# A change to a kernel

A Trainium2 kernel in raw Bass. Each change is traced through the code before it is run; then its result is given, and at the end why.

## The inputs

From the reference program:

~~~python
D_MODEL = 1024
BATCH = 1
SEQ = 512
DEPTH = 2
GRID_W = 64
CHUNK = 128
Q_BLOCK = 128
N_HEADS = 8
N_KV_HEADS = 2
HEAD_DIM = 64
GQA_GROUP = N_HEADS // N_KV_HEADS
ATTN_WIDTH = N_HEADS * HEAD_DIM
KV_WIDTH = N_KV_HEADS * HEAD_DIM
SG_HEADS = 8
SG_HEAD_DIM = 64
SG_WIDTH = SG_HEADS * SG_HEAD_DIM
MIX_WIDTH = ATTN_WIDTH + SG_WIDTH
IN_WIDTH = ATTN_WIDTH + 2 * KV_WIDTH + 2 * SG_WIDTH
D_FF = 2816
CONV_W = 3
ROPE_THETA = 10000.0
EPS = 1e-6
MIX_WIDTH_2 = D_MODEL
ATTN_HEAD_DIM = 64
ATTN_WIDTH_2 = MIX_WIDTH_2 // 4
ATTN_HEADS = ATTN_WIDTH_2 // ATTN_HEAD_DIM
DILATED_PATTERNS = ((128, 1), (512, 4), (2048, 16))
CONV_CH = MIX_WIDTH_2 // 4
CONV_WIDTH = 31
GDN_HEAD_DIM = 128
GDN_WIDTH = MIX_WIDTH_2 - ATTN_WIDTH_2 - CONV_CH
GDN_HEADS = GDN_WIDTH // GDN_HEAD_DIM
GDN_CONV_WIDTH = 4
GDN_CHUNK = 64
FFN_HIDDEN = ((8 * D_MODEL + 3 * 256 - 1) // (3 * 256)) * 256
IN_WIDTH_2 = sum(IN_SPLIT_SIZES)
RMS_EPS = 1e-6
LN_EPS = 1e-5
L2_EPS = 1e-6
def setup_inputs(seed=0):
    out = dict(first_inputs(seed))
    for name, value in second_inputs(seed + 1).items():
        if name != "x":
            out[name + "_2"] = value
    return out
def setup_inputs(seed=0):
    import zlib
    import numpy as np
    out = dict(_drawn_inputs(seed))
    spreads = {}
    factors = {}
    for name, (base, spread) in spreads.items():
        noise = np.random.default_rng([zlib.crc32(name.encode()), seed]).standard_normal(out[name].shape)
        drawn = base * np.exp(spread * noise) if base else spread * noise
        out[name] = jnp.asarray(drawn.astype(out[name].dtype))
    for name, factor in factors.items():
        out[name] = (out[name] * factor).astype(out[name].dtype)
    return out
~~~

## The kernel

This version passes the check below. Parts that the changes do not touch are left out, as marked.

~~~python
import math
from contextlib import ExitStack
import concourse.bass as bass
from concourse import mybir
P = 128
F32 = mybir.dt.float32
F32R = mybir.dt.float32r
BF16 = mybir.dt.bfloat16
ALU = mybir.AluOpType
ACT = mybir.ActivationFunctionType
AX = mybir.AxisListType.X
ds = bass.ds
class Signal:
    def __init__(self, sem, per=1, base=0):
        self.sem, self.per, self.base = sem, per, base
    def at(self, layer, i):
        return layer * self.per + (i + (self.base + 1))
class Order:
    def __init__(self, eng, sem, begun):
        self.eng, self.sem, self.n, self.last, self.begun = eng, sem, 0, None, begun
# ... lines 21 to 24 left out
    def told(self, ins, signal, layer, i):
        ins.then_inc(signal.sem, 1)
        self.last = (signal.sem, signal.at(layer, i))
# ... lines 28 to 30 left out
    def wait_alone(self, sem, value, own=None):
# ... lines 32 to 42 left out
def network(nc, D, out, stop=None):
    SEQ, DM = D["x"].shape[1:]
    DEPTH = D["w_in"].shape[0]
    KD = DM // P
    TB = SEQ // P
# ... lines 48 to 60 left out
    NF = FF // P
# ... lines 62 to 64 left out
    PAIRS_IN, PAIRS_O, PAIRS_UP, PAIRS_DOWN = N_IN // 2, KD // 2, HALF, KD // 2
# ... lines 66 to 72 left out
    GT = D["gdn_short_conv_2"].shape[1]
# ... lines 74 to 77 left out
    NC, NA, NG = CC // P, AH // 2, 3 * GH
# ... lines 79 to 83 left out
    OFF_UP2 = [OFF_O2 + PAIRS_O + hf * (PAIRS_UP + PAIRS_DOWN) for hf in range(2)]
    OFF_DOWN2 = [o + PAIRS_UP for o in OFF_UP2]
    PAIRS2 = OFF_DOWN2[1] + PAIRS_DOWN
    BASE2 = DEPTH * PAIRS1
    PAIRS = BASE2 + DEPTH * PAIRS2
    D_DW, D_BIAS = 0, CT * NC
    D_LNG, D_LNB = D_BIAS + NC, D_BIAS + 2 * NC
    D_SC = D_BIAS + 3 * NC
    D_ON = D_SC + GT * NG
    N_PD = D_ON + 1
    with ExitStack() as ctx:
        def sb(name, shape, dt=F32, on=ctx):
            return on.enter_context(nc.sbuf_tensor(name, shape, dt))
        def sem(name, per=1):
            return Signal(ctx.enter_context(nc.semaphore(name)), per)
        def again(signal, per):
            return Signal(signal.sem, per, DEPTH * signal.per)
        ps = ctx.enter_context(nc.psum_tensor("ps", [P, 8, SEQ], F32))
        ACC, STAT, ROT, TRN = (0, 1), (2, 3), (4, 5), (6, 7)
        x = sb("x_sb", [P, KD, SEQ])
        h_hi, h_lo = sb("h_hi", [P, KD, SEQ], F32R), sb("h_lo", [P, KD, SEQ], F32R)
# ... lines 105 to 108 left out
        ssq = sb("ssq", [P, SEQ])
        sqt = sb("sqt", [P, 2, SEQ])
        lnt = sb("lnt", [P, SEQ])
        ident = sb("ident", [P, P])
        ones = sb("ones", [P, P])
        blk = sb("blk", [P, P])
        negones = sb("negones", [P, P], F32R)
        eps = sb("eps", [P, 2])
        GENS = 4 * DEPTH + 1
        gains = sb("gains", [P, GENS * KD + 2 * DEPTH * KD])
        pa = sb("pa", [P, DEPTH, 14])
        pb = sb("pb", [P, DEPTH, 2 * 2 * NF])
        pc = sb("pc", [P, DEPTH, 2 * 2 * NF])
# ... lines 122 to 132 stand in the diff
        w_loaded = [sem(f"w_loaded{s}") for s in range(2)]
        w_hi_ready = sem("w_hi_ready")
        w_lo_ready = sem("w_lo_ready")
        unit_done = sem("unit_done")
        acc_free = sem("acc_free")
        sq_ready, ssq_done = sem("sq_ready", KD), sem("ssq_done", KD)
        hhi_ready, h_ready = sem("hhi_ready", KD), sem("h_ready", KD)
# ... lines 140 to 209 left out
        def gain(i):
            return gains[:, i:i + 1] if isinstance(i, int) else gains[:, ds(i, 1)]
# ... lines 212 to 214 left out
        with ExitStack() as on:
            xs = sb("xs", [P, TB, DM], on=on)
            rows = sb("rows", [P, 9, P], on=on)
        N_GAINS = GENS * KD + 2 * DEPTH * KD
        ROWS = [N_GAINS] + [14, 4 * NF, 4 * NF, N_PD] * DEPTH
        COLS = [gains[:]] + [t[:, l, :] for l in range(DEPTH) for t in (pa, pb, pc, pd)]
        N_ROWS = len(ROWS)
        with ExitStack() as on:
# ... lines 223 to 243 left out
            rope = sb("rope", [P, 2, SEQ], on=on)
            perm = sb("perm", [P, P], on=on)
# ... lines 246 to 290 left out
        lt, p1, mrs2, msq2 = eg, dm, kb, sqt
# ... lines 292 to 294 left out
        state = ypad[:, 1, 0:GH * P].rearrange("p (h d) -> p h d", d=P)
        states = (state, *(t.rearrange("p (h d) -> p h d", d=P) for t in (mrs2[:, 1, :], eg[:, 0, :])))
        decayed = mrs2[:, 0, :].rearrange("p (h d) -> p h d", d=P)
        og = xT
# ... lines 299 to 308 stand in the diff
                        g = (b * DEPTH + l) * 2 + i
                        yield rows[g * KD:(g + 1) * KD, 0, :], by_rows(D[name][l])
# ... lines 311 to 316 stand in the diff
                        yield rows[i:i + 1, a, r * HD:(r + 1) * HD], D[name][l:l + 1, :]
                yield rows[2:2 + NS, a, :], by_rows(D["sg_norm_g"][l].rearrange("h d -> (h d)"))
                yield rows[2 + NS:2 + NS + NQ, a, :], by_rows(D["attn_out_g"][l])
                yield rows[2 + NS + NQ:2 + 2 * NS + NQ, a, :], by_rows(D["sg_out_g"][l])
                yield rows[0:2 * NF, a + 1, :], by_rows(D["conv_w"][l, 0])
                yield rows[2 * NF:4 * NF, a + 1, :], by_rows(D["conv_w"][l, 1])
                yield rows[0:2 * NF, a + 2, :], by_rows(D["conv_w"][l, 2])
                yield rows[2 * NF:4 * NF, a + 2, :], by_rows(D["conv_b"][l])
                yield rows[D_DW:D_BIAS, a + 3, :], by_rows(D["conv_dw_2"][l].rearrange("t c -> (t c)"))
                for at, name in ((D_BIAS, "conv_dw_bias_2"), (D_LNG, "conv_norm_gain_2"), (D_LNB, "conv_norm_bias_2")):
                    yield rows[at:at + NC, a + 3, :], by_rows(D[name][l])
                yield rows[D_SC:D_ON, a + 3, :], by_rows(D["gdn_short_conv_2"][l].rearrange("t c -> (t c)"))
# ... lines 329 to 335 stand in the diff
            return wv[name][ds(layer, 1), :, k0:k0 + kt, ds(col, P)].rearrange("l p k n -> p (l k) n")
        def plan1(layer):
            yield 0, 1, KD, lambda j, s: weight("w_in", layer, 0, KD, j * 2 * P + (NQ + 1 - s) * P)
            for at, tile0 in ((1, 0), (1 + NQ // 2, NQ + 2 + NS), (1 + NQ // 2 + NS // 2, NQ + 2)):
                yield at, 2, KD, lambda j, s, t=tile0: weight("w_in", layer, 0, KD, j * 2 * P + (t + s) * P)
            yield OFF_O, PAIRS_O, KD, lambda j, s: weight("w_o", layer, 0, KD, j * 2 * P + s * P)
            for hf in range(2):
                yield OFF_UP[hf], PAIRS_UP, KD, lambda j, s, hf=hf: weight(
                    "w_up", layer, 0, KD, j * P + (s * NF + hf * HALF) * P)
                yield OFF_DOWN[hf], PAIRS_DOWN, HALF, lambda j, s, hf=hf: weight(
                    "w_down", layer, hf * HALF, HALF, j * 2 * P + s * P)
        mixed = [t[:, i, :] for t, n in ((ya, NA), (yc, NC), (og, GH)) for i in range(n)]
        def plan2(layer):
            yield 0, NA, KD, lambda j, s: weight("w_in_2", layer, 0, KD, j * 2 * P + s * P)
            yield NA, NC, KD, lambda j, s: weight("w_in_2", layer, 0, KD, j * 2 * P + (3 * NA + s) * P)
            yield NA + NC, NA // 2, KD, lambda j, s: weight("w_in_2", layer, 0, KD, j * 2 * P + (2 * NA + s) * P)
            rest = NA + NC + NA // 2
            yield rest, PAIRS_IN2 - rest, KD, lambda j, s: weight("w_in_2", layer, 0, KD, j * 2 * P + (2 * rest + s) * P)
            yield OFF_O2, PAIRS_O, KD, lambda j, s: weight("w_out_2", layer, 0, KD, j * 2 * P + s * P)
            for hf in range(2):
                yield OFF_UP2[hf], PAIRS_UP, KD, lambda j, s, hf=hf: weight(
                    ("w_gate_2", "w_up_2")[s], layer, 0, KD, j * P + hf * HALF * P)
                yield OFF_DOWN2[hf], PAIRS_DOWN, HALF, lambda j, s, hf=hf: weight(
                    "w_down_2", layer, hf * HALF, HALF, j * 2 * P + s * P)
        block = ctx.enter_context(nc.Block())
        @block.sync
        def _(sp):
            def load(v, s, kt, src):
# ... lines 364 to 379 stand in the diff
                        with sp.Fori(j0, j1) as j:
                            for s in range(2):
                                load(BASE2 + L * PAIRS2 + off + j, s, kt, src(j, s))
                    if off == 0:
                        pairs(0, n)
                        sp.wait_ge(consts_made.sem, 1)
                        sp.wait_ge(rstd_ready.sem, rstd_ready.at(L * 2 + 2 * DEPTH, 0))
                        sp.dma_start(wab[:], D["w_in_2"].rearrange("l (k p) n -> l p k n", p=P)[ds(L, 1), :, :, N_IN2 * P:N_IN2 * P + 2 * GH]
# ... lines 388 to 393 left out
            for n0, n1 in STORES:
                sp.wait_ge(out_kept.sem, n1)
                sp.dma_start(out[0].rearrange("(t p) d -> p t d", p=P)[:, :, n0 * P:n1 * P],
                             xs[:, :, n0 * P:n1 * P]).then_inc(out_stored.sem, 16)
            sp.wait_ge(out_stored.sem, len(STORES) * 16)
            for s in range(2):
# ... lines 400 to 405 stand in the diff
            pool.dma_start(lev[:], D["c_lev"].rearrange("a p n -> p a n")).then_inc(c2_cast.sem, 16)
            pool.dma_start(rope2[:], D["c_rope2"].rearrange("a p n -> p a n")).then_inc(c2_loaded.sem, 16)
            pool.dma_start(perm2[:], D["c_perm2"]).then_inc(c2_loaded.sem, 16)
            pool.dma_start(tri[:], D["c_tri"]).then_inc(c2_loaded.sem, 16)
            def post_low(p, i):
# ... lines 411 to 413 left out
                nc.gpsimd.tensor_tensor(h_lo[:, n, :], pad[i % 2][:, 0:SEQ], h_hi[:, n, :].bitcast(F32),
                                        ALU.subtract).then_inc(plo_pool.sem, 1)
            def post_square_sum(p, n):
# ... lines 417 to 419 left out
                nc.gpsimd.tensor_tensor(ssq[:], sqt[:, 0, :] if n == 1 else ssq[:], sqt[:, n % 2, :], ALU.add)\
# ... lines 421 to 430 left out
            for L in range(DEPTH):
# ... lines 432 to 460 left out
        def _(pe):
            pe.sem_inc(unit_done.sem, 2)
            def unit(v, s, kt, rhs_hi, rhs_lo, wait_rhs):
# ... lines 464 to 466 left out
                pe.wait_ge(acc_free.sem, v * 2 + (s + 1))
# ... lines 468 to 471 left out
                pe.wait_ge(w_lo_ready.sem, v * 2 + (s + 3))
# ... lines 473 to 478 left out
            def first_pair(v, rhs_hi, rhs_lo, wait_rhs, early, late, before, early_low=False):
                def product(k, s, w, r, start=False, stop=False):
                    return pe.matmul(ps[:, ACC[s], :], w[s][:, k, :], r[:, k, :], start=start, stop=stop)
                def high(k, s):
                    product(k, s, whi, rhs_hi, start=k == early[0])
                    product(k, s, whi, rhs_lo)
                pe.wait_ge(w_hi_ready.sem, v * 2 + 1)
                pe.wait_ge(w_lo_ready.sem, v * 2 + 3)
                pe.wait_ge(acc_free.sem, v * 2 + 1)
                for k in early:
                    wait_rhs(k, 0)
                    high(k, 0)
                    product(k, 0, wlo, rhs_hi)
                pe.wait_ge(w_hi_ready.sem, v * 2 + 2)
                pe.wait_ge(acc_free.sem, v * 2 + 2)
                for k in early:
                    high(k, 1)
                low_left = [*early, *late]
                if early_low:
                    pe.wait_ge(w_lo_ready.sem, v * 2 + 4)
                    for k in early:
                        product(k, 1, wlo, rhs_hi)
                    low_left = late
                for k in late:
                    if k == before[0]:
                        before[1]()
                    wait_rhs(k, 0)
                    high(k, 0)
                    mm = product(k, 0, wlo, rhs_hi, stop=k == late[-1])
                    if k == late[-1]:
                        mm.then_inc(unit_done.sem, 1)
                    high(k, 1)
                pe.wait_ge(w_lo_ready.sem, v * 2 + 4)
                for k in low_left:
                    mm = product(k, 1, wlo, rhs_hi, stop=k == low_left[-1])
                mm.then_inc(unit_done.sem, 1)
# ... lines 515 to 531 stand in the diff
                            mm = product(k, s, wlo, rhs_hi, stop=s == 0 and k == KD - 1)
                        if s == 0 and k == KD - 1:
                            mm.then_inc(unit_done.sem, 1)
                for k in range(KD - 3, KD):
                    mm = product(k, 1, wlo, rhs_hi, stop=k == KD - 1)
                mm.then_inc(unit_done.sem, 1)
            def post_norm_sum(p):
                pe.wait_ge(pssq_done.sem, pssq_done.at(p, KD - 4))
                pe.matmul(ps[:, STAT[0], :], ones[:], ssq[:], start=True, stop=False)
                pe.wait_ge(psq_ready.sem, psq_ready.at(p, KD - 2))
                pe.matmul(ps[:, STAT[0], :], ones[:], sqt[:, 0, :], start=False, stop=False)
                pe.wait_ge(psq_ready.sem, psq_ready.at(p, KD - 1))
                pe.matmul(ps[:, STAT[0], :], ones[:], sqt[:, 1, :], start=False, stop=True).then_inc(stat_ready.sem, 1)
            def need_post(p):
                def wait(k, s):
                    if s == 0 and k in LOW_DVE:
                        pe.wait_ge(plo_dve.sem, plo_dve.at(p, LOW_DVE.index(k)))
                    elif s == 0:
                        pe.wait_ge(plo_pool.sem, plo_pool.at(p, LOW_POOL.index(k)))
                return wait
            def need_h(gen):
                def wait(k, s):
# ... lines 554 to 576 stand in the diff
                        pe.wait_ge(rstd_ready.sem, rstd_ready.at(L * 2, 0))
                    if i >= 2:
                        pe.wait_ge(qkrs_ready.sem, qkrs_ready.at(L, i - 2))
                    pe.matmul(ps[:, STAT[i % 2], :], blk[:], msq[:, i % 2, :], start=True, stop=True).then_inc(qkstat_ready.sem, 1)
                def partners(i):
# ... lines 582 to 584 left out
                    pe.matmul(ps[:, ROT[i % 2], :], perm[:], zk[:] if i == 0 else zq[:, i - 1, :],
                              start=True, stop=True).then_inc(rot_ready.sem, 1)
                def gated_sums(t):
# ... lines 588 to 592 left out
                    pe.matmul(ps[:, STAT[t % 2], :], blk[:], msq[:, t % 2, :], start=True, stop=True).then_inc(vvstat_ready.sem, 1)
                def turn_spatial():
                    pe.wait_ge(sgw_loaded.sem, L * 16 + 16)
                    for b in range(2):
                        for i in range(4):
                            mm = pe.transpose(ps[:, TRN[b], i * P:(i + 1) * P], sgw[:, 4 * b + i, :], ident[:])
                        mm.then_inc(wT_ready.sem, 1)
                def turn_values():
                    pe.wait_ge(acc_free.sem, V * 2 + 3)
                    pe.wait_ge(wT_kept.sem, wT_kept.at(L, 0))
                    for kt in range(TB):
                        mm = pe.transpose(ps[:, TRN[0], kt * P:(kt + 1) * P], zv[:, kt * P:(kt + 1) * P], ident[:])
# ... lines 605 to 616 left out
                def mix(t):
# ... lines 618 to 620 left out
                    if t < 2:
                        pe.wait_ge(acc_free.sem, V * 2 + N_IN + 2)
# ... lines 623 to 715 left out
                first_pair(V + OFF_O, a_hi, a_lo, need_merged, range(NQ, NQ + NS), range(NQ), (0, lambda: mixer_sum(NS + 3)),
                           early_low=True)
                with pe.Fori(1, PAIRS_O) as j:
                    for s in range(2):
                        unit(V + OFF_O + j, s, KD, a_hi, a_lo, need_merged)
                first_pair(V + OFF_UP[0], h_hi, h_lo, need_h(L * 2 + 1), range(KD - 2), range(KD - 2, KD),
                           (KD - 1, lambda: norm_sum(L * 2 + 1)))
                for hf in range(2):
                    with pe.Fori(1 - hf, PAIRS_UP) as j:
                        for s in range(2):
                            unit(V + OFF_UP[hf] + j, s, KD, h_hi, h_lo, need_h(L * 2 + 1))
# ... lines 727 to 729 left out
                    first_pair(V + OFF_DOWN[hf], a_hi, a_lo, need_a, range(HALF - 1), [HALF - 1], (None, None))
                    with pe.Fori(1, PAIRS_DOWN) as j:
                        for s in range(2):
                            unit(V + OFF_DOWN[hf] + j, s, HALF, a_hi, a_lo, need_a)
            for L in range(DEPTH):
                V = BASE2 + L * PAIRS2
                G = L * 2 + 2 * DEPTH
                need_in = need_h(G) if L == 0 else need_post(2 * L - 1)
# ... lines 738 to 744 stand in the diff
                    for k in range(KD):
                        for n, (w, r) in enumerate(((wab_hi, h_hi), (wab_lo, h_hi), (wab_hi, h_lo))):
                            mm = pe.matmul(ps[0:2 * GH, TRN[0], :], w[:, k, :], r[:, k, :],
                                           start=(k == 0 and n == 0), stop=(k == KD - 1 and n == 2))
                    mm.then_inc(ab_ready.sem, 1)
                def turn_gates():
                    pe.wait_ge(ab_kept.sem, ab_kept.at(L, 0))
                    for tb in range(TB):
                        mm = pe.transpose(ps[:, TRN[1], tb * P:(tb + 1) * P], probs2[:, 0, tb * P:(tb + 1) * P], ident[:])
                    mm.then_inc(abT_ready.sem, 1)
                def partners(i):
                    pe.wait_ge(acc_free.sem, V * 2 + i + 3)
# ... lines 757 to 760 left out
                    pe.matmul(ps[:, ROT[i % 2], :], perm2[:], za[:, i, :], start=True, stop=True).then_inc(rot2_ready.sem, 1)
                def turn_values():
                    pe.wait_ge(acc_free.sem, V * 2 + 3 * NA + 2 * NC + 2)
                    pe.wait_ge(ab_kept.sem, ab_kept.at(L, 0))
                    pe.wait_ge(gate_in.sem, gate_in.at(L, 0))
                    for i in range(NA):
                        for kt in range(TB):
                            mm = pe.transpose(ps[:, TRN[i], kt * P:(kt + 1) * P], za[:, 2 * NA + i, kt * P:(kt + 1) * P], ident[:])
                        mm.then_inc(v2T_ready.sem, 1)
                def scores(h, b):
# ... lines 771 to 776 left out
                    for i in range(2):
                        qb = 2 * b + i
                        pe.matmul(ps[:, STAT[i], :], qkr2[r:r + 64, t, qb * P:(qb + 1) * P], qkr2[r:r + 64, NA + t, :],
# ... lines 780 to 805 left out
                def l2_sums(i):
# ... lines 807 to 809 left out
                    pe.matmul(ps[:, (STAT + ROT)[i % 4], :], ones[:], l2s[:, i % 4, :], start=True, stop=True).then_inc(l2stat.sem, 1)
                def decay_sums():
# ... lines 812 to 816 left out
                    pe.matmul(ps[:, TRN[0], NCOL:2 * NCOL], ones[:], gflat, start=True, stop=True).then_inc(G_ready.sem, 1)
# ... lines 818 to 844 left out
                pe.wait_ge(acc_free.sem, V * 2 + N_IN2 + 2)
# ... lines 846 to 963 left out
                for c in range(NCH):
                    at = slice(c * CH, (c + 1) * CH)
                    pe.wait_ge(state_ready.sem, state_ready.at(L, c))
                    for h in range(GH):
                        mm = pe.matmul(ps[:, ROT[c % 2], h * P:(h + 1) * P], wTf[:, h, at], states[c % 3][:, h, :],
# ... lines 969 to 972 left out
                    if c < NCH - 1:
                        pe.wait_ge(vn_ready.sem, vn_ready.at(L, c))
                        for h in range(GH):
                            mm = pe.matmul(ps[:, TRN[c % 2], h * P:(h + 1) * P], kout[:, h, c, :], vns[c % 2][:, h, :],
# ... lines 977 to 981 left out
                for h in range(GH):
# ... lines 983 to 985 left out
                    pe.matmul(ps[:, STAT[h % 2], :], ones[:], msq2[:, h % 2, :], start=True, stop=True).then_inc(ogstat.sem, 1)
# ... lines 987 to 989 left out
                def post_sum(i):
                    pe.wait_ge(yssq_done.sem, yssq_done.at(L, i * (KD - 1) + KD - 2))
                    pe.matmul(ps[:, STAT[1], :], ones[:], prod[:], start=True, stop=False)
                    pe.wait_ge(ysq_ready.sem, ysq_ready.at(L, i * KD + KD - 1))
                    pe.matmul(ps[:, STAT[1], :], ones[:], cv[1][:], start=False, stop=True).then_inc(ystat_ready.sem, 1)
                with pe.Fori(0, PAIRS_O) as j:
# ... lines 996 to 1002 stand in the diff
                            unit(V + OFF_UP2[hf] + j, s, KD, h_hi, h_lo, need_post(2 * L))
                    def need_a2(k, s, hf=hf):
                        if s == 0:
                            pe.wait_ge(a2_ready.sem, a2_ready.at(L, hf * HALF + k))
                    first_pair(V + OFF_DOWN2[hf], a_hi, a_lo, need_a2, range(HALF - 1), [HALF - 1], (None, None))
                    with pe.Fori(1, PAIRS_DOWN) as j:
# ... lines 1009 to 1011 left out
            for n in range(KD):
                pe.wait_ge(x2_ready.sem, x2_ready.at(DEPTH - 1, KD + n))
                if n >= 2:
                    pe.wait_ge(out_kept.sem, n - 1)
                for tb in range(TB):
                    mm = pe.transpose(ps[:, ACC[n % 2], tb * P:(tb + 1) * P], x[:, n, tb * P:(tb + 1) * P], ident[:])
                mm.then_inc(out_turned.sem, 1)
# ... lines 1019 to 1028 stand in the diff
                act.activation(whi[s][:, 0:kt, :], raw[s][:, 0:kt, :], ACT.Copy).then_inc(w_hi_ready.sem, 1)
            def rs(dst, src, width, e=0):
                act.activation(lnt[:], src, ACT.Ln, bias=eps[:, e:e + 1], scale=1.0 / width).then_inc(act_step.sem, 1)
                order.n += 1
                act.wait_ge(act_step.sem, order.n)
                return act.activation(dst, lnt[:], ACT.Exp, scale=-0.5)
            def logs_and_exps():
                act.preload_act_table_set("natural_log_exp_and_others")
            def norm_rstd(gen):
                logs_and_exps()
                act.wait_ge(stat_ready.sem, stat_ready.at(gen, 0))
                order.settle()
# ... lines 1041 to 1057 stand in the diff
                act.wait_ge(params_kept.sem, N_ROWS)
                act.dma_start(sgw, D["sg_w"][ds(L, 1)].rearrange("l h p q -> p (l h) q")).then_inc(sgw_loaded.sem, 16)
                for r in range(2):
                    act.dma_start(sgb[64 * r:64 * r + 64, :, :],
                                  D["sg_b"][ds(L, 1), r::2, :].to_broadcast([64, NS, P])).then_inc(sgb_loaded.sem, 16)
                norm_rstd(L * 2)
                def head_rs(i, stat, rsig):
                    act.wait_ge(stat.sem, stat.at(L, i))
                    order.settle()
                    order.told(rs(mrs[:, i % 2, :], ps[:, STAT[i % 2], :], HD), rsig, L, i)
                def qk_square(i):
                    act.wait_ge(acc_free.sem, V * 2 + i + 4)
                    if i >= 2:
                        act.wait_ge(qkstat_ready.sem, qkstat_ready.at(L, i - 2))
                    order.told(act.activation(msq[:, i % 2, :], zk[:] if i == 0 else zq[:, i - 1, :], ACT.Square), qksq_ready, L, i)
# ... lines 1073 to 1088 left out
                def gelu(i):
                    z = vv[:, i, :] if i < NS else u[:, i - NS, :]
                    act.wait_ge(acc_free.sem, V * 2 + (NQ + 2 + i + 3))
# ... lines 1092 to 1219 left out
                with act.Fori(0, PAIRS_O) as j:
                    for s in range(2):
                        hi_next(V + OFF_O + 1 + j, s, KD)
                        split_h(L * 2 + 1, j * 2 + s, s, lambda: act.wait_ge(acc_free.sem, (V + OFF_O + j) * 2 + (s + 3)))
                norm_rstd(L * 2 + 1)
                order.restart()
                for hf in range(2):
                    def centered_tap(j, s, kt, hf=hf):
# ... lines 1228 to 1233 left out
                        act.wait_ge(acc_free.sem, v * 2 + (s + 3))
                        col = s * NF + hf * HALF + j
                        act.activation(cv[s][:], pad[s][:, 1:SEQ + 1], ACT.Identity,
                                       scale=param(pb, L, 2 * NF + col), bias=param(pc, L, 2 * NF + col))\
# ... lines 1238 to 1255 left out
                    def drain(j, kt, hf=hf):
                        v = V + OFF_DOWN[hf] + j
                        for s in range(2):
                            hi_next(v + 1, s, kt)
                            if hf == 1:
                                split_h(L * 2 + 2, j * 2 + s, s, lambda: act.wait_ge(acc_free.sem, v * 2 + (s + 3)))
# ... lines 1262 to 1264 left out
            for L in range(DEPTH):
                V = BASE2 + L * PAIRS2
                G = L * 2 + 2 * DEPTH
# ... lines 1268 to 1319 left out
                for i in range(N_IN2):
                    hi_next(V + (i // 2 + 1), i % 2, KD)
                    n = i - 3 * NA - 2 * NC
                    if 0 <= n < NG:
                        act.wait_ge(acc_free.sem, V * 2 + i + 3)
                        order.told(act.activation(gqkv[n], zp[:, n % 2, GT - 1:GT - 1 + SEQ], ACT.Copy,
                                                  scale=param(pd, L, D_SC + (GT - 1) * NG + n)), sc_center, L, n)
# ... lines 1327 to 1333 left out
                    if i == 8:
                        for t in range(NC):
                            act.wait_ge(acc_free.sem, V * 2 + (2 * NA + NC + t + 3))
# ... lines 1337 to 1394 left out
                for c in range(NCH):
# ... lines 1396 to 1398 left out
                    if c == 0:
# ... lines 1400 to 1402 left out
                        for h in range(GH):
                            act.wait_ge(acc_free.sem, V * 2 + (N_IN2 - GH + h + 3))
# ... lines 1405 to 1429 left out
                def post_square(i, v, j, s):
                    act.wait_ge(acc_free.sem, v * 2 + (s + 3))
# ... lines 1432 to 1434 left out
                    act.activation(cv[s][:], tile(y, n), ACT.Square).then_inc(ysq_ready.sem, 1)
# ... lines 1436 to 1449 left out
                def post_norm(i, gen):
# ... lines 1451 to 1453 left out
                    def square(n):
                        if n >= 2:
                            act.wait_ge(pssq_done.sem, pssq_done.at(p, max(n - 3, 0)))
                        act.activation(sqt[:, n % 2, :], x[:, n, :], ACT.Square).then_inc(psq_ready.sem, 1)
                    def high(n):
# ... lines 1459 to 1464 left out
                        act.activation(h_hi[:, n, :], x[:, n, :], ACT.Identity, scale=gain(gen * KD + n)).then_inc(phhi_ready.sem, 1)
# ... lines 1466 to 1480 left out
                for hf in range(2):
                    def feed2(j, kt, hf=hf):
# ... lines 1483 to 1487 left out
                        act.wait_ge(acc_free.sem, v * 2 + 3)
# ... lines 1489 to 1496 left out
                    if hf == 0:
                        with act.Fori(0, PAIRS_DOWN - 1) as j:
                            for s in range(2):
                                hi_next(V + OFF_DOWN2[hf] + 1 + j, s, HALF)
                        for s in range(2):
                            hi_next(V + OFF_DOWN2[hf] + PAIRS_DOWN, s, KD)
                    else:
                        post_squares(1, V + OFF_DOWN2[hf], 0, HALF)
                        with act.Fori(1, PAIRS_DOWN - 1) as j:
                            post_squares(1, V + OFF_DOWN2[hf] + j, j, HALF)
                        last_post_squares(1, V + OFF_DOWN2[hf] + PAIRS_DOWN - 1)
                if L + 1 < DEPTH:
                    post_norm(1, G + 2)
                else:
                    post_rstd(1)
                    for n in range(KD):
                        act.wait_ge(out_turned.sem, n + 1)
                        act.activation(xs[:, :, n * P:(n + 1) * P], ps[:, ACC[n % 2], :].rearrange("p (t d) -> p t d", d=P),
                                       ACT.Copy).then_inc(out_kept.sem, 1)
        @block.vector
        def _(dve):
            order = Order(dve, dve_step.sem, consts_made)
# ... lines 1519 to 1521 left out
            dve.memset(rows[:], 1.0).then_inc(dve_step.sem, 1)
            order.n, order.last = 4, (dve_step.sem, 4)
            order.settle()
            dve.tensor_scalar(negones[:], ones[:], -1.0, None, ALU.mult).then_inc(consts_made.sem, 1)
            dve.wait_ge(consts_made.sem, 1)
            dve.sem_inc(acc_free.sem, 2)
            dve.sem_inc(w_lo_ready.sem, 2)
            def low(v, s, kt):
# ... lines 1530 to 1540 stand in the diff
                    dve.wait_ge(ssq_done.sem, ssq_done.at(gen, n - 1))
                if first:
                    ins = dve.tensor_copy(ssq[:], sqt[:, s, :])
                else:
                    ins = dve.tensor_tensor(ssq[:], ssq[:], sqt[:, s, :], ALU.add)
                order.told(ins, ssq_done, gen, n)
            def low_half(gen, n):
                dve.wait_ge(hhi_ready.sem, hhi_ready.at(gen, n))
                ins = dve.scalar_tensor_tensor(tile(h_lo, n), tile(x, n), gain(gen * KD + n),
                                               tile(h_hi, n).bitcast(F32), ALU.mult, ALU.subtract)
                order.told(ins, h_ready, gen, n)
# ... lines 1552 to 1561 stand in the diff
                dve.wait_ge(rstd_ready.sem, rstd_ready.at(L * 2, 0))
                dests = [zv[:], zk[:]] + [t[:, i, :] for t, m in ((zq, NQ), (vv, NS), (u, NS)) for i in range(m)]
                def qk_norm(i):
                    z = dests[i + 1]
# ... lines 1566 to 1568 left out
                def qk_rotary(i):
# ... lines 1570 to 1572 left out
                    order.told(dve.tensor_tensor(t2[:], ps[:, ROT[i % 2], :], rope[:, 1, :], ALU.mult), rot_used, L, i)
                    order.step(dve.tensor_tensor(t1[:], z, rope[:, 0, :], ALU.mult))
                    order.settle()
                    order.told(dve.tensor_tensor(z, t1[:], t2[:], ALU.add), rope_ready, L, i)
                def qk_low(i):
                    dve.wait_ge(qr_ready.sem, qr_ready.at(L, i))
                    if i == 0:
                        order.step(dve.tensor_tensor(kl[0][:], kd[0], kr[0][:].bitcast(F32), ALU.subtract))
                        order.told(dve.tensor_tensor(kl[1][:], kd[1], kr[1][:].bitcast(F32), ALU.subtract), ql_ready, L, 0)
                    else:
                        order.step(dve.tensor_tensor(qab[64:128, i - 1, 0, :], zq[0:64, i - 1, :],
                                                     qab[0:64, i - 1, 0, :].bitcast(F32), ALU.subtract))
                        order.told(dve.tensor_tensor(qab[0:64, i - 1, 1, :], zq[64:128, i - 1, :],
                                                     qab[64:128, i - 1, 1, :].bitcast(F32), ALU.subtract), ql_ready, L, i)
# ... lines 1587 to 1590 left out
                for i, z in enumerate(dests):
                    dve.wait_ge(unit_done.sem, V * 2 + i + 3)
                    dve.tensor_tensor(z, ps[:, ACC[i % 2], :], rstd[:], ALU.mult).then_inc(acc_free.sem, 1)
                    order.last = (acc_free.sem, V * 2 + i + 3)
# ... lines 1595 to 1677 left out
                def residual(v, s, n):
                    dve.wait_ge(unit_done.sem, v * 2 + (s + 3))
                    dve.tensor_tensor(tile(x, n), tile(x, n), ps[:, ACC[s], :], ALU.add).then_inc(acc_free.sem, 1)
                    order.last = (acc_free.sem, v * 2 + (s + 3))
# ... lines 1682 to 1698 left out
                for hf in range(2):
                    def scaled(j, s, hf=hf):
                        v = V + OFF_UP[hf] + j
                        dve.wait_ge(unit_done.sem, v * 2 + (s + 3))
                        dve.tensor_tensor(pad[s][:, 1:SEQ + 1], ps[:, ACC[s], :], rstd[:], ALU.mult).then_inc(acc_free.sem, 1)
# ... lines 1704 to 1717 left out
                    def gated_low(j, hf=hf):
                        t = hf * HALF + j
                        dve.wait_ge(ahi_ready.sem, ahi_ready.at(L, t))
                        dve.tensor_tensor(tile(a_lo, j), prod[:], tile(a_hi, j).bitcast(F32), ALU.subtract).then_inc(a_ready.sem, 1)
# ... lines 1722 to 1760 left out
            for L in range(DEPTH):
                V = BASE2 + L * PAIRS2
                G = L * 2 + 2 * DEPTH
# ... lines 1764 to 1773 left out
                def project(i, dst):
                    dve.wait_ge(unit_done.sem, V * 2 + i + 3)
                    order.settle()
                    dve.tensor_tensor(dst, ps[:, ACC[i % 2], :], rstd[:], ALU.mult).then_inc(acc_free.sem, 1)
                    order.last = (acc_free.sem, V * 2 + i + 3)
# ... lines 1779 to 1844 left out
                def taps(k0, k1):
                    for k in range(k0, k1):
                        order.settle()
                        for t in range(NC):
                            w = param(pd, L, D_DW + k * NC + t)
                            src = ypad[:, t, k:k + SEQ]
# ... lines 1851 to 2001 left out
                def branch(i, v, j, more, kt):
                    for s in range(2):
# ... lines 2004 to 2009 left out
                        ins.then_inc(acc_free.sem, 1)
                        order.last = (acc_free.sem, v * 2 + (s + 3))
# ... lines 2012 to 2026 left out
                def post_norm(i, gen, more):
                    def post_low(n):
                        dve.wait_ge(phhi_ready.sem, phhi_ready.at(2 * L + i, n))
                        dve.scalar_tensor_tensor(h_lo[:, n, :], x[:, n, :], gain(gen * KD + n), h_hi[:, n, :].bitcast(F32),
                                                 ALU.mult, ALU.subtract).then_inc(plo_dve.sem, 1)
# ... lines 2032 to 2049 left out
                for hf in range(2):
                    def scaled2(j, s, hf=hf):
                        v = V + OFF_UP2[hf] + j
                        dve.wait_ge(unit_done.sem, v * 2 + (s + 3))
                        dve.tensor_tensor(cv[s][:], ps[:, ACC[s], :], rstd[:], ALU.mult).then_inc(acc_free.sem, 1)
                    def gated2(j, hf=hf):
# ... lines 2056 to 2058 left out
                        dve.wait_ge(acc_free.sem, v * 2 + 4)
                        dve.tensor_tensor(prod[:], cv[0][:], cv[1][:], ALU.mult).then_inc(prod2_ready.sem, 1)
                    def gated2_low(j, hf=hf):
                        t = hf * HALF + j
                        dve.wait_ge(a2hi_ready.sem, a2hi_ready.at(L, t))
                        dve.tensor_tensor(tile(a_lo, j), prod[:], tile(a_hi, j).bitcast(F32), ALU.subtract).then_inc(a2_ready.sem, 1)
# ... lines 2065 to 2090 left out
def constants(seq, head_dim, grid_w, theta, patterns):
    import numpy as np
    f = np.float32
    ident = np.eye(P, dtype=f)
    blk = np.kron(np.eye(2, dtype=f), np.ones((64, 64), f))
# ... lines 2096 to 2098 left out
    rope, perm = np.zeros((2, P, seq), f), np.zeros((P, P), f)
# ... lines 2100 to 2104 left out
        rope[0, p], rope[1, p] = np.cos(ang), np.sin(ang) * (f(-1) if i < half // 2 else f(1))
# ... lines 2106 to 2118 left out
    low = lambda n: np.where(n > 0, f(0), f(-1e30))
# ... lines 2120 to 2124 left out
def kernel(**inputs):
# ... lines 2126 to 2132 left out
    D = {n[3:]: nc.dram_tensor(n, a.shape, mybir.dt.from_np(a.dtype), kind="ExternalInput").ap() for n, a in arrays.items()}
# ... lines 2134 to 2137 left out
~~~

## The check

Each version is built for the chip and then run in the instruction-level simulator with its race detector on. The run must end, and the outputs must be finite and agree with the reference within bounds. A version can fail by a data race, a semaphore race, a deadlock, NaN or inf, wrong values, a read of memory that it has not written, or a refusal by the build. The simulator fills memory that was never written with NaN and refuses most reads of bytes that still belong to an earlier tile. The race detector takes semaphore waits and drains, with what follows from them, as order. Queue order serves between TensorE's matmuls and transposes, except in the row-tile case below; on another engine it does not order a compute instruction's write after an earlier compute instruction's read, whatever the distance. It also counts as data races, when nothing orders them, two engines on one PSUM bank and 32-partition quadrant, reads included; two matmuls from different row tiles of one tiling mode into one bank and quadrant; and two Pool instructions in which different Q7 cores both read or both write the same 16 partitions, the cores being counted from each operand's start partition. A wait on an engine's compute instruction covers its earlier compute instructions. Most reads of SBUF or PSUM bytes last written under another tensor's name are refused, padding included.

## Change 1, to the kernel above

~~~diff
--- before.py
+++ after.py
@@ -122,11 +122,11 @@
         pd = sb("pd", [P, DEPTH, N_PD])
         gate_par = sb("gate_par", [P, 2, DEPTH, GH])
         sb("align_a", [P, 16])
-        setup_loaded = sem("setup_loaded")
+        first_loaded, setup_loaded = sem("first_loaded"), sem("setup_loaded")
         consts_made = sem("consts_made")
         params_turned = sem("params_turned")
         params_kept = sem("params_kept")
-        x_loaded = sem("x_loaded")
+        x_loaded = [sem(f"x_loaded{c}") for c in range(2)]
         x_turned = sem("x_turned")
         x_ready = sem("x_ready", KD)
         act_step, dve_step, pool_step = sem("act_step"), sem("dve_step"), sem("pool_step")
@@ -299,10 +299,7 @@
         gqkv = [t[:, i, :] for t in (gq, gk, gv) for i in range(GH)]
         def by_rows(src):
             return src.rearrange("(r p) -> r p", p=P)
-        def setup_rows():
-            for dst, name in ((ident, "c_ident"), (blk, "c_blk"), (perm, "c_perm")):
-                yield dst[:], D[name]
-            yield rope[:], D["c_rope"].rearrange("a p n -> p a n")
+        def first_rows():
             for l in range(DEPTH):
                 for b, names in enumerate((("attn_norm_g", "ffn_norm_g"), ("attn_pre_norm_2", "ffn_pre_norm_2"))):
                     for i, name in enumerate(names):
@@ -311,6 +308,12 @@
                 for i, name in enumerate(("attn_post_norm_2", "ffn_post_norm_2")):
                     g = GENS + 2 * l + i
                     yield rows[g * KD:(g + 1) * KD, 0, :], by_rows(D[name][l])
+        def setup_tables():
+            for dst, name in ((blk, "c_blk"), (perm, "c_perm")):
+                yield dst[:], D[name]
+            yield rope[:], D["c_rope"].rearrange("a p n -> p a n")
+        def setup_rows():
+            for l in range(DEPTH):
                 a = 1 + 4 * l
                 for i, name in enumerate(("q_norm_g", "k_norm_g")):
                     for r in range(2):
@@ -329,7 +332,8 @@
                 yield rows[D_ON:N_PD, a + 3, :], by_rows(D["gdn_out_norm_2"][l])
             for i, name in enumerate(("gdn_a_log_2", "gdn_dt_bias_2")):
                 yield gate_par[:, i, :, :], D[name].unsqueeze(0).to_broadcast([P, DEPTH, GH])
-        SETUP = [16 * sum(1 for _ in setup_rows())]
+        FIRST = 16 * (1 + sum(1 for _ in first_rows()))
+        SETUP = 16 * (sum(1 for _ in setup_tables()) + sum(1 for _ in setup_rows()))
         wv = {n: D[n].rearrange("l (k p) n -> l p k n", p=P) for n in
               ("w_in", "w_o", "w_up", "w_down", "w_in_2", "w_out_2", "w_gate_2", "w_up_2", "w_down_2")}
         def weight(name, layer, k0, kt, col):
@@ -364,16 +368,17 @@
                 sp.wait_ge(w_lo_ready.sem, v * 2 + (s + 1))
                 sp.wait_ge(consts_made.sem, 1)
                 sp.dma_start(raw[s][:, 0:kt, :], src).then_inc(w_loaded[s].sem, 16)
-            sp.dma_start(xs[:], D["x"][0].rearrange("(t p) d -> p t d", p=P)).then_inc(x_loaded.sem, 16)
-            sp.wait_ge(consts_made.sem, 1)
-            for n, (dst, src) in enumerate(setup_rows()):
-                if n % 2 == 1:
-                    sp.dma_start(dst, src).then_inc(setup_loaded.sem, 16)
-            with sp.Fori(0, DEPTH) as L:
+            for c in range(2):
+                sp.dma_start(xs[:, :, c * SEQ:(c + 1) * SEQ], D["x"][0].rearrange("(t p) d -> p t d", p=P)[:, :, c * SEQ:(c + 1) * SEQ])\
+                    .then_inc(x_loaded[c].sem, 16)
+            for L in range(DEPTH):
                 for off, n, kt, src in plan1(L):
                     with sp.Fori(0, n) as j:
                         for s in range(2):
                             load(L * PAIRS1 + off + j, s, kt, src(j, s))
+                    if L == 0 and off == 0:
+                        for dst, from_ in setup_rows():
+                            sp.dma_start(dst, from_).then_inc(setup_loaded.sem, 16)
             with sp.Fori(0, DEPTH) as L:
                 for off, n, kt, src in plan2(L):
                     def pairs(j0, j1, off=off, kt=kt, src=src):
@@ -400,6 +405,12 @@
                 sp.wait_ge(w_loaded[s].sem, 16 * (PAIRS + 1))
         @block.gpsimd
         def _(pool):
+            for n in range(1, KD):
+                pool.wait_ge(sq_ready.sem, sq_ready.at(0, n))
+                if n > 1:
+                    pool.wait_ge(ssq_done.sem, ssq_done.at(0, n - 1))
+                nc.gpsimd.tensor_tensor(ssq[:], sqt[:, 0, :] if n == 1 else ssq[:], sqt[:, n % 2, :], ALU.add)\
+                    .then_inc(ssq_done.sem, 2 if n == 1 else 1)
             pool.wait_ge(h_ready.sem, h_ready.at(2 * DEPTH, KD - 1))
             for dst, name in ((mask_s, "c_mask_s"), (mask_t, "c_mask_t"), (times, "c_times"), (ident_b, "c_ident")):
                 pool.dma_start(dst[:], D[name]).then_inc(c2_cast.sem, 16)
@@ -515,17 +526,16 @@
             def norm_sum(gen):
                 pe.wait_ge(ssq_done.sem, ssq_done.at(gen, KD - 1))
                 pe.matmul(ps[:, STAT[0], :], ones[:], ssq[:], start=True, stop=True).then_inc(stat_ready.sem, 1)
-            def stream_pair(v, rhs_hi, rhs_lo, wait_rhs, before_last):
+            def stream_pair(v, rhs_hi, rhs_lo, wait_rhs, before):
                 def product(k, s, w, r, start=False, stop=False):
                     return pe.matmul(ps[:, ACC[s], :], w[s][:, k, :], r[:, k, :], start=start, stop=stop)
-                for s in range(2):
-                    pe.wait_ge(w_lo_ready.sem, v * 2 + (s + 3))
-                    pe.wait_ge(acc_free.sem, v * 2 + (s + 1))
                 for k in range(KD):
-                    if k == KD - 1:
-                        before_last()
+                    before(k)
                     wait_rhs(k, 0)
                     for s in range(2):
+                        if k == 0:
+                            pe.wait_ge(w_lo_ready.sem, v * 2 + (s + 3))
+                            pe.wait_ge(acc_free.sem, v * 2 + (s + 1))
                         product(k, s, whi, rhs_hi, start=k == 0)
                         product(k, s, whi, rhs_lo)
                         if s == 0 or k < KD - 3:
@@ -554,23 +564,40 @@
                     if s == 0:
                         pe.wait_ge(h_ready.sem, h_ready.at(gen, k))
                 return wait
-            pe.wait_ge(setup_loaded.sem, SETUP[0])
+            XB = ROT + TRN
+            def turn_x(n):
+                pe.wait_ge(x_loaded[n // TB].sem, 16)
+                if n >= 4:
+                    pe.wait_ge(h_ready.sem, h_ready.at(0, n - 4))
+                for tb in range(TB):
+                    mm = pe.transpose(ps[:, XB[n % 4], tb * P:(tb + 1) * P], xs[:, tb, n * P:(n + 1) * P], ident[:])
+                mm.then_inc(x_turned.sem, 1)
+            def turn_rows(i):
+                if i == 1:
+                    pe.wait_ge(setup_loaded.sem, SETUP)
+                if i >= 5:
+                    pe.wait_ge(params_kept.sem, i - 3)
+                r, at = ROWS[i], i % 4 * P
+                pe.transpose(ps[:, STAT[1], at:at + r], rows[0:r, i, :], ident[0:r, 0:r]).then_inc(params_turned.sem, 1)
+            def before_tile(k):
+                if k + 4 < KD:
+                    turn_x(k + 4)
+                if k >= 4:
+                    turn_rows(2 * k - 7)
+                    turn_rows(2 * k - 6)
+                if k == KD - 1:
+                    norm_sum(0)
+            pe.wait_ge(first_loaded.sem, FIRST)
             pe.wait_ge(consts_made.sem, 1)
-            for i, r in enumerate(ROWS):
-                bank = TRN[i % 2]
-                if i >= 2:
-                    pe.wait_ge(params_kept.sem, i - 1)
-                pe.transpose(ps[:, bank, 0:r], rows[0:r, i, :], ident[0:r, 0:r]).then_inc(params_turned.sem, 1)
-            pe.wait_ge(x_loaded.sem, 16)
-            for n in range(KD):
-                if n >= 2:
-                    pe.wait_ge(x_ready.sem, n - 1)
-                for tb in range(TB):
-                    mm = pe.transpose(ps[:, ROT[n % 2], tb * P:(tb + 1) * P], xs[:, tb, n * P:(n + 1) * P], ident[:])
-                mm.then_inc(x_turned.sem, 1)
-            with pe.Fori(0, DEPTH) as L:
+            turn_rows(0)
+            for n in range(4):
+                turn_x(n)
+            for L in range(DEPTH):
                 V = L * PAIRS1
-                first_pair(V, h_hi, h_lo, need_h(L * 2), range(KD - 2), range(KD - 2, KD), (KD - 1, lambda: norm_sum(L * 2)))
+                if L == 0:
+                    stream_pair(V, h_hi, h_lo, need_h(0), before_tile)
+                else:
+                    first_pair(V, h_hi, h_lo, need_h(L * 2), range(KD - 2), range(KD - 2, KD), (KD - 1, lambda: norm_sum(L * 2)))
                 def head_sums(i):
                     pe.wait_ge(qksq_ready.sem, qksq_ready.at(L, i))
                     if i == 0:
@@ -738,7 +765,7 @@
                 if L == 0:
                     first_pair(V, h_hi, h_lo, need_in, range(KD - 2), range(KD - 2, KD), (KD - 1, lambda: norm_sum(G)))
                 else:
-                    stream_pair(V, h_hi, h_lo, need_in, lambda: post_norm_sum(2 * L - 1))
+                    stream_pair(V, h_hi, h_lo, need_in, lambda k: k == KD - 1 and post_norm_sum(2 * L - 1))
                 def gate_columns():
                     pe.wait_ge(rstd_ready.sem, rstd_ready.at(G, 0))
                     pe.wait_ge(wab_split.sem, wab_split.at(L, 1))
@@ -996,7 +1023,7 @@
                     for s in range(2):
                         unit(V + OFF_O2 + j, s, KD, a_hi, a_lo, need_merged2)
                 post_sum(0)
-                stream_pair(V + OFF_UP2[0], h_hi, h_lo, need_post(2 * L), lambda: post_norm_sum(2 * L))
+                stream_pair(V + OFF_UP2[0], h_hi, h_lo, need_post(2 * L), lambda k: k == KD - 1 and post_norm_sum(2 * L))
                 for hf in range(2):
                     with pe.Fori(1 - hf, PAIRS_UP) as j:
                         for s in range(2):
@@ -1019,10 +1046,12 @@
         @block.scalar
         def _(act):
             order = Order(act, act_step.sem, consts_made)
+            act.dma_start(ident[:], D["c_ident"]).then_inc(first_loaded.sem, 16)
             act.wait_ge(consts_made.sem, 1)
-            for n, (dst, src) in enumerate(setup_rows()):
-                if n % 2 == 0:
-                    act.dma_start(dst, src).then_inc(setup_loaded.sem, 16)
+            for dst, src in first_rows():
+                act.dma_start(dst, src).then_inc(first_loaded.sem, 16)
+            for dst, src in setup_tables():
+                act.dma_start(dst, src).then_inc(setup_loaded.sem, 16)
             def hi_next(v, s, kt):
                 act.wait_ge(w_loaded[s].sem, v * 16 + 16)
                 act.wait_ge(unit_done.sem, v * 2 + (s + 1))
@@ -1041,17 +1070,21 @@
                 order.told(rs(rstd[:], ps[:, STAT[0], :], DM), rstd_ready, gen, 0)
             def split_h(gen, n, s, wait_x):
                 wait_x()
-                if not (isinstance(gen, int) and n < 2):
-                    act.wait_ge(ssq_done.sem, ssq_done.at(gen, n - 2))
+                act.wait_ge(ssq_done.sem, ssq_done.at(gen, n - 2))
                 act.activation(sqt[:, s, :], tile(x, n), ACT.Square).then_inc(sq_ready.sem, 1)
                 act.activation(tile(h_hi, n), tile(x, n), ACT.Identity, scale=gain(gen * KD + n))\
                     .then_inc(hhi_ready.sem, 1)
-            for s in range(2):
-                hi_next(0, s, KD)
-            act.wait_ge(consts_made.sem, 1)
-            act.wait_ge(params_kept.sem, N_ROWS)
+            XB = ROT + TRN
+            act.wait_ge(params_kept.sem, 1)
             for n in range(KD):
-                split_h(0, n, n % 2, lambda n=n: act.wait_ge(x_ready.sem, n + 1))
+                if n == 2:
+                    for s in range(2):
+                        hi_next(0, s, KD)
+                act.wait_ge(x_turned.sem, n + 1)
+                act.activation(h_hi[:, n, :], ps[:, XB[n % 4], :], ACT.Identity, scale=gain(n)).then_inc(hhi_ready.sem, 1)
+                if n >= 2:
+                    act.wait_ge(ssq_done.sem, ssq_done.at(0, n - 2))
+                act.activation(sqt[:, n % 2, :], ps[:, XB[n % 4], :], ACT.Square).then_inc(sq_ready.sem, 1)
             with act.Fori(0, DEPTH) as L:
                 V = L * PAIRS1
                 act.wait_ge(unit_done.sem, V * 2 + 2)
@@ -1530,11 +1563,10 @@
                 dve.wait_ge(w_hi_ready.sem, v * 2 + (s + 1))
                 dve.tensor_tensor(wlo[s][:, 0:kt, :], raw[s][:, 0:kt, :], whi[s][:, 0:kt, :].bitcast(F32),
                                   ALU.subtract).then_inc(w_lo_ready.sem, 1)
-            for i, r in enumerate(ROWS):
+            def keep_rows(i):
                 dve.wait_ge(params_turned.sem, i + 1)
-                dve.tensor_copy(COLS[i], ps[:, TRN[i % 2], 0:r]).then_inc(params_kept.sem, 1)
-            for s in range(2):
-                low(0, s, KD)
+                dve.tensor_copy(COLS[i], ps[:, STAT[1], i % 4 * P:i % 4 * P + ROWS[i]]).then_inc(params_kept.sem, 1)
+            keep_rows(0)
             def grown(gen, n, s, first):
                 dve.wait_ge(sq_ready.sem, sq_ready.at(gen, n))
                 if not first:
@@ -1552,10 +1584,19 @@
             def tail(gen, n, s, first):
                 grown(gen, n, s, first)
                 low_half(gen, n)
+            XB = ROT + TRN
             for n in range(KD):
-                dve.wait_ge(x_turned.sem, n + 1)
-                order.told(dve.tensor_copy(x[:, n, :], ps[:, ROT[n % 2], :]), x_ready, 0, n)
-                tail(0, n, n % 2, n == 0)
+                dve.wait_ge(sq_ready.sem, sq_ready.at(0, n))
+                order.told(dve.tensor_copy(x[:, n, :], ps[:, XB[n % 4], :]), x_ready, 0, n)
+                if n == 0:
+                    dve.wait_ge(params_kept.sem, 1)
+                order.told(dve.scalar_tensor_tensor(h_lo[:, n, :], ps[:, XB[n % 4], :], gain(n), h_hi[:, n, :].bitcast(F32),
+                                                    ALU.mult, ALU.subtract), h_ready, 0, n)
+                if n in (2, 3):
+                    low(0, n - 2, KD)
+                if n >= 4:
+                    keep_rows(2 * n - 7)
+                    keep_rows(2 * n - 6)
             order.restart()
             with dve.Fori(0, DEPTH) as L:
                 V = L * PAIRS1
~~~

### Trace

1. Hunks in order.
- Semaphores: `first_loaded` added; `x_loaded` becomes two.
- `setup_rows` split into `first_rows` (`rows[:, 0, :]`), `setup_tables` (`blk`, `perm`, `rope`), `setup_rows` (`rows[:, 1..8, :]`, `gate_par`); constants `FIRST`, `SETUP`.
- SP: `xs` in two halves; layer loop unrolled; `setup_rows` DMAs after pair 0.
- Pool: new `ssq` sum for generation 0, increments `ssq_done`.
- PE: `stream_pair` waits moved into k == 0; `turn_x` into banks XB = (4,5,6,7); `turn_rows` into STAT[1] = bank 3, columns `i % 4 * P`; layer loop unrolled; two callers adapted.
- ACT: `ident` and first rows DMA; `split_h` wait unconditional; `h_hi` and `sqt` read from PSUM.
- DVE: `keep_rows` from bank 3; `x`, `h_lo` read from PSUM; `low(0, ·)` moved.

2. Numbers: KD = 8, TB = 4, SEQ = 512, GENS = 9, N_GAINS = 72 + 32 = 104, N_ROWS = 9. Each bank holds 512 fp32. `x_loaded[n // TB]`: tiles 0-3 cover columns 0-511, tiles 4-7 cover 512-1023, matching the two DMAs. NF = 22, so 4·NF = 88 ≤ 128 fits a 128-column slot.

3. Load counts. `first_rows` yields 2 × (4 + 2) = 12, plus `ident`: FIRST = 208; ACT issues exactly 13 such DMAs. SETUP counts 3 tables from ACT and all `setup_rows` from SP; the only new wait is for the full total. The writes to `rows` follow the memset: ACT has `act.wait_ge(consts_made.sem, 1)`, and SP passes the same wait inside `load` before the setup DMAs. The `ident` DMA precedes that wait; the printed lines show no other writer of `ident`, and lines 1519-1521 are left out. `setup_tables` reach DVE through `turn_rows(1)`'s wait, then `params_turned`. SP's pair 0 load needs `w_lo_ready >= 1, 2`, given by `dve.sem_inc(w_lo_ready.sem, 2)`, so the setup DMAs are issued.

4. Banks 4-7. `turn_x(n)` increments `x_turned`; ACT waits `x_turned >= n + 1`, reads the bank twice, and the second read increments `sq_ready`. DVE waits `sq_ready.at(0, n)` = n + 1 before its two reads, so ACT and DVE never share a bank. `turn_x(n+4)` waits `h_ready.at(0, n)`, raised by DVE's last read, which covers its copy and, through `sq_ready`, ACT's reads. These banks are ordered. Gains are read after `params_kept >= 1` on both engines.

5. Pool sum. n = 1 reads `sqt[:, 0]`, `sqt[:, 1]` after `sq_ready >= 2`, then adds 2: `ssq_done` = 2. n = 2 waits `at(0, 1)` = 2, gives 3; n = 7 gives 8 = `at(0, 7)`, which `norm_sum(0)` needs. ACT's square n = 2 waits `at(0, 0)` = 1, met by the jump to 2; n = 3 waits 2; n = 4 overwrites slot 0 after 3, which is Pool's n = 2. n = 3 overwrites slot 1 after 2, Pool's n = 1. All operands are SBUF with 128 partitions from 0. A single increment meets each wait. `split_h(gen, 0)` now waits `at(gen, -2)` = 8·gen − 1, positive for gen ≥ 1 and reached in the previous generation.

6. Deadlock? PE: `before_tile(0)` runs `turn_x(4)`, needing `h_ready >= 1` from DVE n = 0, which needs ACT n = 0 and `turn_x(0)`: available. At k = 0 PE waits `w_lo_ready >= 3` and `>= 4`, from `low(0, 0)` at DVE n = 2 and `low(0, 1)` at n = 3; these need `hi_next` at ACT n = 2 and tiles 0-3, turned before the loop. k = 1..3 turn tiles 5-7. At k = 4, `turn_rows(1)`, `turn_rows(2)` come before `wait_rhs(4)`; DVE does `h_lo` 4, then `keep_rows(1)`, `(2)`. At k = 6 `turn_rows(5)` waits `params_kept >= 2`, `turn_rows(6)` for 3; k = 7 waits 4 and 5, and `keep_rows(3)`, `(4)` ran at DVE n = 5. No cycle forms.

7. Bank 3: are PE writes kept apart from DVE reads of the same bank? The writer is `pe.transpose(ps[:, STAT[1], at:at + r], ...)`, all 128 partitions; the reader is `dve.tensor_copy(COLS[i], ps[:, STAT[1], i % 4 * P:...])`, all 128 partitions. The removed block alternated `TRN[i % 2]` and waited `params_kept >= i - 1`, so writer and reader were on different banks; that separation goes with it.
- i = 0: columns 0-103, read by `keep_rows(0)` after `params_turned >= 1`. `turn_rows(1)` comes after PE's waits on `h_ready`, raised by later DVE instructions, so this pair is ordered.
- i = 1 (columns 128-141) and i = 2 (columns 256-343) are issued back to back at k = 4; `turn_rows(2)` has no wait, since `if i >= 5` is false. `keep_rows(1)` waits only `params_turned >= 2`, raised by transpose 1. So DVE's read of bank 3 and transpose 2's write of bank 3 have no order in either direction: DVE has not waited for 3, and PE's last DVE wait is `h_ready.at(0, 3)`, earlier than `keep_rows(1)`.
The Trainium skill, PSUM — Partial Sum Buffer, states that two engines on one bank and quadrant collide even at disjoint columns, and the check counts that as a data race. The fault stands at i = 1 against i = 2.

8. Later trips. At k = 5 `turn_rows(3)`, `(4)` run after `wait_rhs(4)` only, `h_ready >= 5`, raised before `keep_rows(1)`, `(2)`: those reads are unordered against these writes too. At k = 6 `params_kept >= 2` orders transpose 5 after `keep_rows(1)` by address slot, while `keep_rows(2)`, `(3)`, `(4)` may still read the bank; `wait_rhs(5)` covers (1) and (2) only. At k = 7 `keep_rows(7)` waits `params_turned >= 8` and meets transpose 8 unordered. The waits guard column slots, never the bank.

9. Remaining places. `norm_sum(0)` writes bank 2, apart from bank 3; ACC banks 0-1 are guarded by the moved `acc_free` waits before `start=k == 0`. The adapted lambdas call `post_norm_sum` only at k = 7, as before. `h_hi` written as F32R by an Identity from PSUM and `scalar_tensor_tensor` with one PSUM tensor input are within the one-PSUM-input rule. How the left-out PE lines take an integer L cannot be seen. No buffer grows.

10. Weighing. Counts agree, no wait cycle forms, banks 4-7 and `sqt` are ordered. The missing order on bank 3 between `keep_rows(1)` and `turn_rows(2)` follows from the printed waits and holds on every schedule, early in layer 0; the repeats at k = 5 to 7 come after it. The forecast is a data race by PSUM bank conflict.

Verdict before the run: it fails with a data race (chance of passing: 5 in 100).

### Result

The version failed with a data race.

~~~text
PsumBankConflict: PSUM bank conflict (core 0): DVE READ(ps) and the earlier PE WRITE(ps) both use PSUM bank 3, partitions 0-31, and nothing orders them: the earlier instruction is PE instruction #67 and engine DVE is only synchronized with PE instructions through #58.
Prior Instruction I-1329 :  PE Matmult out=[dt.float32@ps_set+1536:[[4096, 128], [1, 117]]] in=[dt.float32@ident_set:[[128, 117], [1, 117]], dt.float32@rows_set+512:[[1152, 117], [1, 128]]] start_tensor_calc=True stop_tensor_calc=True is_transpose=True tile_size=(128, 128) tile_position=(0, 0)  update:S[params_turned]++1
Current Instruction I-12292 : DVE TensorCopy wait:S[params_turned]>=2 out=[dt.float32@pa_set:[[28, 128], [1, 14]]] in=[dt.float32@ps_set+1664:[[4096, 128], [1, 14]]]  update:S[params_kept]++1
  F
~~~

## Trying a fix

Steps 7 and 8 found it: the DVE read at `ps_set+1664`, 14 wide, is `keep_rows(1)`; the PE write, 117 wide from `rows_set+512`, is `turn_rows(4)`. Every row transpose must wait for the previous `keep_rows`, since bank 3 is shared whatever the columns.

~~~diff
--- before.py
+++ after.py
@@ -576,6 +576,6 @@
                 if i == 1:
                     pe.wait_ge(setup_loaded.sem, SETUP)
-                if i >= 5:
-                    pe.wait_ge(params_kept.sem, i - 3)
+                if i >= 1:
+                    pe.wait_ge(params_kept.sem, i)
                 r, at = ROWS[i], i % 4 * P
                 pe.transpose(ps[:, STAT[1], at:at + r], rows[0:r, i, :], ident[0:r, 0:r]).then_inc(params_turned.sem, 1)
~~~

Transpose i now follows the read by `keep_rows(i - 1)`, and each `keep_rows(i)` already follows transpose i, so bank 3 has one user at a time. At k, `turn_rows(2 * k - 6)` waits for `keep_rows(2 * k - 7)` of DVE trip n = k, which needs only tile k, turned by k = 3, and the transpose just issued: no cycle. Bank 2 stays apart for `norm_sum(0)`. A second fault behind left-out lines remains the main risk. Chance of passing: 86 in 100.

The patched version passed the check.

The run confirms that the wait closes the bank 3 race in the simulator; the patched version was not run on a chip. It cures the fault. It gives up back-to-back transposes of a pair: PE stops for a DVE copy between them. "Every row transpose must wait" is too strong, since one wait per pair on each side would also do: PE for the reads of the pair before, and DVE for both transposes of its own pair. "needs only tile k" is false: trip n = k also follows `low(0, 0)` and `low(0, 1)`, which need weights.

## Why change 1 failed

The rule is the check's: two engines on one bank and quadrant race when nothing orders their accesses. The Trainium skill, PSUM — Partial Sum Buffer, states that such accesses collide even at disjoint columns, with an error status and wrong data for the reader, so a run on a chip would be harmed when they overlap (not run). The original kernel alternated `TRN[i % 2]` and waited `params_kept >= i - 1`.

The trace in hindsight. Step 7 decided it. It put the fault at `keep_rows(1)` against `turn_rows(2)`, while the run reported a pair that step 8 lists. Both lack order by the printed waits, and the patched version orders both, as it does the k = 6 and k = 7 pairs of step 8. One clause of step 8 is false: at k = 6 `keep_rows(2)` cannot still read the bank, since `wait_rhs(5)` (`h_ready >= 6`) comes before transpose 5 and covers it, as the step's own next clause says; of the reads listed there, `keep_rows(3)` and `(4)` are unordered against that transpose. Step 3 left the writers of `ident` to unseen lines, and step 9 the integer L. The failing run shows that the build accepts the integer L; the patched version keeps those lines and those of steps 3 to 6, except for the `params_kept` wait in `turn_rows` that step 6 counts. That settles the kept lines for the simulator only.

To carry over. When alternating PSUM banks are replaced by column slots in one bank, check that every PE write is ordered against every DVE or ACT access to that bank in the same 32-partition quadrant, one way or the other; waits that guard only the column slot are not enough.
